# Extra zero matmuls on TensorE during the memory-row transposes, reusing the start-up warm-up tiles

A Trainium2 kernel in Tile, reviewed for correctness before it was run.

## The reference

~~~python
import math
import jax, jax.numpy as jnp
from jax import lax
import numpy as np
D_MODEL = 1024
BATCH = 1
SEQ = 512
DEPTH = 2
MEM_LEN = 256
N_MIXERS = 2
N_LAYERS_A = (DEPTH + 1) // 2
N_LAYERS_B = DEPTH // 2
MEM_HEADS = 4
MEM_HEAD_DIM = 128
MEM_W = MEM_HEADS * MEM_HEAD_DIM
CHUNK = 128
A_WIDTH = D_MODEL
A_GROUPS = 8
A_GROUP_DIM = A_WIDTH // A_GROUPS
MLA_HEADS = 8
Q_LORA = 512
KV_LORA = 256
NOPE_DIM = 128
ROPE_DIM = 64
V_DIM = 128
QK_DIM = NOPE_DIM + ROPE_DIM
ROPE_BASE = 10000.0
Q_BLOCK = 128
N_GROUPS = 4
EXPERTS_PER_GROUP = 8
N_EXPERTS = N_GROUPS * EXPERTS_PER_GROUP
TOP_K = 2
EXPERT_FF = 256
TOKEN_BLOCK = 2048
EPS = 1e-6
kernel_name = "hybrid_gmlp_mla_memory_hmoe"
def rms_norm(x, g):
    xf = x.astype(jnp.float32)
    y = xf * lax.rsqrt(jnp.mean(xf * xf, axis=-1, keepdims=True) + EPS)
    return (y * g.astype(jnp.float32)).astype(x.dtype)
def layer_norm(x, g, b):
    xf = x.astype(jnp.float32)
    mu = jnp.mean(xf, axis=-1, keepdims=True)
    var = jnp.mean(jnp.square(xf - mu), axis=-1, keepdims=True)
    y = (xf - mu) * lax.rsqrt(var + EPS)
    return (y * g.astype(jnp.float32) + b.astype(jnp.float32)).astype(x.dtype)
def rope(x, pos):
    r = x.shape[-1]
    half = r // 2
    inv = ROPE_BASE ** (-(jnp.arange(half, dtype=jnp.float32) * 2.0 / r))
    ang = pos.astype(jnp.float32)[:, :, None, None] * inv
    cos, sin = jnp.cos(ang), jnp.sin(ang)
    xf = x.astype(jnp.float32)
    x1, x2 = xf[..., :half], xf[..., half:]
    return jnp.concatenate([x1 * cos - x2 * sin, x1 * sin + x2 * cos], axis=-1).astype(x.dtype)
def causal_block_attention(q, k, v):
    b, s, h, dk = q.shape
    nb = s // Q_BLOCK
    scale = dk ** -0.5
    qb = q.reshape(b, nb, Q_BLOCK, h, dk).transpose(1, 0, 2, 3, 4)
    kpos = jnp.arange(s)
    neg = jnp.finfo(jnp.float32).min
    def one_block(args):
        i, qi = args
        sc = jnp.einsum('bqhd,bkhd->bhqk', qi, k, preferred_element_type=jnp.float32) * scale
        qpos = i * Q_BLOCK + jnp.arange(Q_BLOCK)
        sc = jnp.where(kpos[None, :] <= qpos[:, None], sc, neg)
        p = jax.nn.softmax(sc, axis=-1)
        return jnp.einsum('bhqk,bkhd->bqhd', p.astype(v.dtype), v)
    out = lax.map(one_block, (jnp.arange(nb), qb))
    return out.transpose(1, 0, 2, 3, 4).reshape(b, s, h, v.shape[-1])
def memory_attention(q, mem_k, mem_v, qn_g, kn_g):
    q = rms_norm(q, qn_g)
    k = rms_norm(mem_k, kn_g)
    sc = jnp.einsum('bshd,bmhd->bhsm', q, k, preferred_element_type=jnp.float32) * (MEM_HEAD_DIM ** -0.5)
    p = jax.nn.softmax(sc, axis=-1)
    o = jnp.einsum('bhsm,bmhd->bshd', p.astype(mem_v.dtype), mem_v)
    return o.reshape(q.shape[0], q.shape[1], MEM_W)
def gmlp_mixer(h, w_in, ln_g, ln_b, w_s, b_s):
    b, s, _ = h.shape
    z = h @ w_in
    uv = jax.nn.gelu(z[..., :2 * A_WIDTH], approximate=False)
    u, v = uv[..., :A_WIDTH], uv[..., A_WIDTH:]
    q_mem = z[..., 2 * A_WIDTH:].reshape(b, s, MEM_HEADS, MEM_HEAD_DIM)
    v = layer_norm(v, ln_g, ln_b)
    vc = v.reshape(b, s // CHUNK, CHUNK, A_GROUPS, A_GROUP_DIM)
    causal = jnp.tril(jnp.ones((CHUNK, CHUNK), dtype=bool))
    w = jnp.where(causal[None], w_s, jnp.zeros((), w_s.dtype))
    mixed = jnp.einsum('gts,bnsgc->bntgc', w, vc) + b_s.T[None, None, :, :, None]
    return u * mixed.reshape(b, s, A_WIDTH), q_mem
def mla_mixer(h, positions, w_in, q_norm_g, kv_norm_g, w_q_up, w_kv_up, qn_g, kn_g):
    b, s, _ = h.shape
    z = h @ w_in
    o1 = Q_LORA
    o2 = o1 + KV_LORA
    o3 = o2 + ROPE_DIM
    cq = rms_norm(z[..., :o1], q_norm_g)
    ckv = rms_norm(z[..., o1:o2], kv_norm_g)
    k_rope = z[..., o2:o3]
    q_mem = z[..., o3:].reshape(b, s, MEM_HEADS, MEM_HEAD_DIM)
    q = (cq @ w_q_up).reshape(b, s, MLA_HEADS, QK_DIM)
    kv = (ckv @ w_kv_up).reshape(b, s, MLA_HEADS, NOPE_DIM + V_DIM)
    k_nope, v = kv[..., :NOPE_DIM], kv[..., NOPE_DIM:]
    k_rope = jnp.broadcast_to(k_rope[:, :, None, :], (b, s, MLA_HEADS, ROPE_DIM))
    k = jnp.concatenate([k_nope, k_rope], axis=-1)
    q = rms_norm(q, qn_g)
    k = rms_norm(k, kn_g)
    q = jnp.concatenate([q[..., :NOPE_DIM], rope(q[..., NOPE_DIM:], positions)], axis=-1)
    k = jnp.concatenate([k[..., :NOPE_DIM], rope(k[..., NOPE_DIM:], positions)], axis=-1)
    o = causal_block_attention(q, k, v)
    return o.reshape(b, s, MLA_HEADS * V_DIM), q_mem
def hierarchical_moe(h, w_group, b_group, w_expert, b_expert, w_gate, w_up, w_down):
    b, s, d = h.shape
    t = h.reshape(-1, d)
    n = t.shape[0]
    g_prob = jax.nn.softmax((t @ w_group).astype(jnp.float32) + b_group.astype(jnp.float32), axis=-1)
    g_idx = jnp.argmax(g_prob, axis=-1)
    g_w = jnp.take_along_axis(g_prob, g_idx[:, None], axis=-1)
    e_logits = ((t @ w_expert).astype(jnp.float32) + b_expert.astype(jnp.float32))
    e_logits = e_logits.reshape(n, N_GROUPS, EXPERTS_PER_GROUP)
    e_sel = jnp.take_along_axis(e_logits, g_idx[:, None, None], axis=1)[:, 0]
    e_prob = jax.nn.softmax(e_sel, axis=-1)
    top_w, top_i = lax.top_k(e_prob, TOP_K)
    top_w = top_w / jnp.sum(top_w, axis=-1, keepdims=True)
    expert_id = g_idx[:, None] * EXPERTS_PER_GROUP + top_i
    weights = g_w * top_w
    combine = jnp.sum(jax.nn.one_hot(expert_id, N_EXPERTS, dtype=jnp.float32) * weights[..., None], axis=1)
    tb = math.gcd(n, TOKEN_BLOCK)
    nb = n // tb
    def expert_block(args):
        xb, cb = args
        gate = jnp.einsum('td,edf->tef', xb, w_gate)
        up = jnp.einsum('td,edf->tef', xb, w_up)
        act = jax.nn.silu(gate) * up * cb[..., None].astype(xb.dtype)
        return jnp.einsum('tef,efd->td', act, w_down)
    y = lax.map(expert_block, (t.reshape(nb, tb, d), combine.reshape(nb, tb, N_EXPERTS)))
    return y.reshape(b, s, d)
def setup_inputs(seed: int = 0) -> dict:
    key = jax.random.key(seed)
    ks = iter(jax.random.split(key, 40))
    f32 = jnp.float32
    def nrm(shape, scale):
        return jax.random.normal(next(ks), shape, f32) * scale
    def gain(shape):
        return 1.0 + 0.05 * jax.random.normal(next(ks), shape, f32)
    D = D_MODEL
    a_in = 2 * A_WIDTH + MEM_W
    a_out = A_WIDTH + MEM_W
    b_in = Q_LORA + KV_LORA + ROPE_DIM + MEM_W
    b_out = MLA_HEADS * V_DIM + MEM_W
    x = jax.random.normal(next(ks), (BATCH, SEQ, D), f32)
    mem = jax.random.normal(next(ks), (BATCH, MEM_LEN, D), f32)
    offsets = jax.random.randint(next(ks), (BATCH, 1), 0, 4096, dtype=jnp.int32)
    positions = offsets + jnp.arange(SEQ, dtype=jnp.int32)[None, :]
    return {
        "x": x,
        "mem": mem,
        "positions": positions,
        "mem_norm_g": gain((D,)),
        "w_mem_kv": nrm((D, 2 * MEM_W), D ** -0.5),
        "mem_qn_g": gain((DEPTH, MEM_HEAD_DIM)),
        "mem_kn_g": gain((DEPTH, MEM_HEAD_DIM)),
        "norm1_g": gain((DEPTH, D)),
        "norm2_g": gain((DEPTH, D)),
        "a_w_in": nrm((N_LAYERS_A, D, a_in), D ** -0.5),
        "a_ln_g": gain((N_LAYERS_A, A_WIDTH)),
        "a_ln_b": nrm((N_LAYERS_A, A_WIDTH), 0.02),
        "a_w_s": nrm((N_LAYERS_A, A_GROUPS, CHUNK, CHUNK), CHUNK ** -0.5),
        "a_b_s": gain((N_LAYERS_A, A_GROUPS, CHUNK)),
        "a_w_out": nrm((N_LAYERS_A, a_out, D), a_out ** -0.5),
        "b_w_in": nrm((N_LAYERS_B, D, b_in), D ** -0.5),
        "b_q_norm_g": gain((N_LAYERS_B, Q_LORA)),
        "b_kv_norm_g": gain((N_LAYERS_B, KV_LORA)),
        "b_w_q_up": nrm((N_LAYERS_B, Q_LORA, MLA_HEADS * QK_DIM), Q_LORA ** -0.5),
        "b_w_kv_up": nrm((N_LAYERS_B, KV_LORA, MLA_HEADS * (NOPE_DIM + V_DIM)), KV_LORA ** -0.5),
        "b_qn_g": gain((N_LAYERS_B, QK_DIM)),
        "b_kn_g": gain((N_LAYERS_B, QK_DIM)),
        "b_w_out": nrm((N_LAYERS_B, b_out, D), b_out ** -0.5),
        "moe_w_group": nrm((DEPTH, D, N_GROUPS), D ** -0.5),
        "moe_b_group": nrm((DEPTH, N_GROUPS), 0.01),
        "moe_w_expert": nrm((DEPTH, D, N_EXPERTS), D ** -0.5),
        "moe_b_expert": nrm((DEPTH, N_EXPERTS), 0.01),
        "moe_w_gate": nrm((DEPTH, N_EXPERTS, D, EXPERT_FF), D ** -0.5),
        "moe_w_up": nrm((DEPTH, N_EXPERTS, D, EXPERT_FF), D ** -0.5),
        "moe_w_down": nrm((DEPTH, N_EXPERTS, EXPERT_FF, D), EXPERT_FF ** -0.5),
    }
def reference(x, mem, positions, mem_norm_g, w_mem_kv, mem_qn_g, mem_kn_g, norm1_g, norm2_g,
              a_w_in, a_ln_g, a_ln_b, a_w_s, a_b_s, a_w_out,
              b_w_in, b_q_norm_g, b_kv_norm_g, b_w_q_up, b_w_kv_up, b_qn_g, b_kn_g, b_w_out,
              moe_w_group, moe_b_group, moe_w_expert, moe_b_expert, moe_w_gate, moe_w_up, moe_w_down):
    b = x.shape[0]
    m = mem.shape[1]
    mem_kv = rms_norm(mem, mem_norm_g) @ w_mem_kv
    mem_k = mem_kv[..., :MEM_W].reshape(b, m, MEM_HEADS, MEM_HEAD_DIM)
    mem_v = mem_kv[..., MEM_W:].reshape(b, m, MEM_HEADS, MEM_HEAD_DIM)
    for i in range(DEPTH):
        h = rms_norm(x, norm1_g[i])
        j = i // N_MIXERS
        if i % N_MIXERS == 0:
            mix, q_mem = gmlp_mixer(h, a_w_in[j], a_ln_g[j], a_ln_b[j], a_w_s[j], a_b_s[j])
            w_out = a_w_out[j]
        else:
            mix, q_mem = mla_mixer(h, positions, b_w_in[j], b_q_norm_g[j], b_kv_norm_g[j],
                                   b_w_q_up[j], b_w_kv_up[j], b_qn_g[j], b_kn_g[j])
            w_out = b_w_out[j]
        mem_out = memory_attention(q_mem, mem_k, mem_v, mem_qn_g[i], mem_kn_g[i])
        x = x + jnp.concatenate([mix, mem_out], axis=-1) @ w_out
        x = x + hierarchical_moe(rms_norm(x, norm2_g[i]), moe_w_group[i], moe_b_group[i],
                                 moe_w_expert[i], moe_b_expert[i], moe_w_gate[i],
                                 moe_w_up[i], moe_w_down[i])
    return x
_drawn_inputs = setup_inputs
def setup_inputs(seed=0):
    import zlib
    import numpy as np
    out = dict(_drawn_inputs(seed))
    spreads = {}
    factors = {'mem_norm_g': 3.658,
     'mem_qn_g': 3.913,
     'mem_kn_g': 5.099,
     'a_ln_b': 2.887,
     'b_q_norm_g': 6.228,
     'b_kv_norm_g': 3.19,
     'b_qn_g': 5.131,
     'b_kn_g': 4.851,
     'moe_b_group': 5.88,
     'moe_b_expert': 4.064}
    for name, (base, spread) in spreads.items():
        noise = np.random.default_rng([zlib.crc32(name.encode()), seed]).standard_normal(out[name].shape)
        drawn = base * np.exp(spread * noise) if base else spread * noise
        out[name] = __import__('jax').numpy.asarray(drawn.astype(out[name].dtype))
    for name, factor in factors.items():
        out[name] = (out[name] * factor).astype(out[name].dtype)
    return out
~~~

## The kernel before

This version passed the check below.

Parts that the change does not touch are left out, as marked.

~~~python
import math
from contextlib import ExitStack
import concourse.bass as bass
import concourse.tile as tile
from concourse import mybir
from concourse.bass import ds
from concourse.masks import make_identity, make_upper_triangular
F32 = mybir.dt.float32
FR = mybir.dt.float32r
BF = mybir.dt.bfloat16
F16 = mybir.dt.float16
I32 = mybir.dt.int32
U32 = mybir.dt.uint32
AF = mybir.ActivationFunctionType
ALU = mybir.AluOpType
AX = mybir.AxisListType
ENG = mybir.EngineType
EPS = 1e-6
S, D, NT, CAP = 512, 1024, 4, 64
NEG = -1.0e30
INV_FREQ = [
    1.0, 0.7498942017555237, 0.5623413324356079, 0.4216965138912201, 0.3162277638912201,
# ... lines 23 to 30 left out
UN = []
RK, RV = {3: [0]}, {1: [1], 2: [2], 3: [3]}
WARM = 7
FT = ([0,1],[2],[3])
def flat(ap):
    return ap.rearrange("p a b -> p (a b)")
class Kern:
    NU = 39
    AHEAD = 3
    SA = 3
    def __init__(self, tc, ctx, args):
        self.tc, self.nc, self.a, self.ctx = tc, tc.nc, args, ctx
        self.n = 0
        pool = lambda name, bufs, **kw: ctx.enter_context(tc.tile_pool(name=name, bufs=bufs, **kw))
# ... lines 45 to 59 left out
    def unit(self, shape, dt=F32, name="u"):
        n_ = self.nm(name)
        return self.U.tile([128] + list(shape), dt, tag="u", name=n_)
    def bank(self, shape, name="ps", p=128, dt=F32):
        return self.ps.tile([p] + list(shape), dt, tag="ps", name=self.nm(name))
    def k4(self, shape, dt=F32, name="k4"):
        return self.tmp.tile([128] + list(shape), dt, tag="k4", name=self.nm(name), bufs=4)
    def k2(self, shape, dt=F32, name="k2"):
        return self.tmp.tile([128] + list(shape), dt, tag="k2", name=self.nm(name), bufs=3)
    def k1(self, shape, dt=F32, name="k1"):
        return self.tmp.tile([128] + list(shape), dt, tag="k1", name=self.nm(name), bufs=5)
    def t(self, shape, dt=F32, tag="t", bufs=2, p=128):
        return self.tmp.tile([p] + list(shape), dt, tag=tag, name=self.nm(tag), bufs=bufs)
    def s(self, shape, dt=F32, tag=None, bufs=None, p=128):
        n = 1
        for v in shape:
            n *= v
        tag = tag or f"s{n}{dt}"
        return self.sm.tile([p] + list(shape), dt, tag=tag, name=self.nm(tag), bufs=bufs)
    def const(self, shape, dt=F32, name="c", p=128):
        n = self.nm(name)
        return self.cst.tile([p] + list(shape), dt, tag=n, name=n)
    def gate(self, inst, after):
        if inst is not None and after is not None:
            self.tc.add_manual_dep(
                inst.ins, after.ins.name,
                mybir.DependencyInfo(mybir.DependencyClass.NoSync, mybir.DependencyReason.DATA),
                reason="memory order")
    def mm3(self, out, A, B, first, last):
        mm = self.nc.tensor.matmul
        mm(out, A[0], B[0], start=first, stop=False)
        mm(out, A[0], B[1], start=False, stop=False)
        self.last_mm = mm(out, A[1], B[0], start=False, stop=last)
    def mm3s(self, items, first, last):
        for i, (x, y) in enumerate(((0, 0), (1, 0), (0, 1))):
            for out, A, B in items:
                self.last_mm = self.nc.tensor.matmul(out, A[x], B[y], start=first and i == 0, stop=last and i == 2)
    def tr(self, out, in_):
        k = in_.shape[0]
        self.last_mm = self.nc.tensor.transpose(out, in_, self.ident[:k, :k])
    def split(self, hi, lo, src, after=None):
        self.gate(self.nc.scalar.copy(hi, src), after)
        return self.nc.vector.tensor_sub(lo, src, hi.bitcast(F32))
    def split_scaled(self, hi, lo, src, scale):
        self.nc.scalar.mul(hi, src, scale)
        return self.nc.vector.scalar_tensor_tensor(
            out=lo, in0=src, scalar=scale, in1=hi.bitcast(F32), op0=ALU.mult, op1=ALU.subtract)
    def sumsq(self, src, out):
        n = src.free_size()
        junk = self.t([512], BF, "junk", 1)[:, :n]
        if len(src.shape) == 3:
            junk = junk.rearrange("p (a b) -> p a b", a=src.shape[1])
        return self.nc.scalar.activation(junk, src, AF.Square, accum_out=out)
    def rstd(self, ss, n, out=None, eps=EPS):
        w = ss.free_size()
        ms = self.s([w])
        self.nc.gpsimd.tensor_scalar(ms, ss, 1.0 / n, eps, op0=ALU.mult, op1=ALU.add)
        r = out if out is not None else self.s([w])
        self.nc.gpsimd.tensor_tensor(out=r, in0=ms, in1=self.mhalf[:, 0:w], op=ALU.pow)
        return r
    def row_scale(self, src, t, out=None, after=None):
        ss, h = self.s([1]), self.s([2])
        r = out if out is not None else self.s([1], tag=f"r_{t}", bufs=2)
        for i in range(2):
            self.gate(self.sumsq(src[:, i * 512:i * 512 + 512], h[:, i:i + 1]), after)
        self.nc.gpsimd.tensor_scalar(ss, h[:, 0:1], h[:, 1:2], None, op0=ALU.add)
        self.rstd(ss, D, out=r)
        if out is not None:
            return r
        e = self.s([1], tag=f"e_{t}", bufs=2)
        self.nc.gpsimd.tensor_scalar(e, ss, EPS / D, EPS * EPS, op0=ALU.mult, op1=ALU.add)
        return r, e
    def gain(self, i, k):
        if i < 0:
            return self.G0[:, k % 4, k // 4:k // 4 + 1]
        return self.G[:, k % 4, 2 * i + k // 4:2 * i + k // 4 + 1]
    def bload(self, dst, row, eng=None):
        (eng or self.nc.gpsimd).dma_start(dst, row.partition_broadcast(128))
        return dst
    def add(self, view, shape, gain=None):
        self.pending.append((view, shape, gain))
    def _load(self):
        i = self.loaded
        if i >= len(self.pending):
            return
        view, shape, _ = self.pending[i]
        raw = self.unit(shape, F32, "wr")
        d = self.nc.sync.dma_start(raw, view)
        if 0 <= i - self.AHEAD < len(self.splits):
            self.gate(d, self.splits[i - self.AHEAD][2])
        self.raws.append(raw)
        self.loaded += 1
    def _split(self, gated=True, later=None):
        i = self.split_upto
        if i >= len(self.pending):
            return
        while self.loaded <= i:
            self._load()
        raw, (_, shape, gain) = self.raws[i], self.pending[i]
        hi, lo = self.unit(shape, FR, "wh"), self.unit(shape, FR, "wl")
        f = flat if len(shape) == 2 else (lambda a: a)
        if gain is None:
            parts = [(f(hi), f(lo), f(raw), None)]
        else:
            parts = [(hi[:, j], lo[:, j], raw[:, j], self.gain(gain[0], gain[1] + j)) for j in range(shape[0])]
        for h, l, r, g in parts:
            a = self.nc.scalar.copy(h, r) if g is None else self.nc.scalar.mul(h, r, g)
            if gated and i > self.SA and self.marks:
                self.gate(a, self.marks[min(i - 1 - self.SA, len(self.marks) - 1)])
        self.last_hi = a
        def lows():
            for h, l, r, g in parts:
                if g is None:
                    b = self.nc.vector.tensor_sub(l, r, h.bitcast(F32))
                else:
                    b = self.nc.vector.scalar_tensor_tensor(out=l, in0=r, scalar=g, in1=h.bitcast(F32), op0=ALU.mult,
                                                            op1=ALU.subtract)
            self.splits[i][2] = b
        self.splits.append([hi, lo, None])
        if later is None:
            lows()
        else:
            later.append(lows)
        self.split_upto += 1
        while self.loaded < min(len(self.pending), i + 1 + self.AHEAD):
            self._load()
    def get(self):
        i = self.used
        while self.split_upto <= i:
            self._split()
        while self.split_upto <= min(i + self.SA, len(self.pending) - 1):
            self._split()
        self.used += 1
        return self.splits[i][0], self.splits[i][1]
    def done(self):
        self.marks.append(self.last_mm)
    def xload(self, layer, e, parts=range(6)):
        a, eng = self.a, self.nc.sync
        gu = [a[name][layer, ds(e, 1)].rearrange("o (a p j) f -> p a (o j) f", a=2, j=4)
              for name in ("moe_w_gate", "moe_w_up")]
        d = a["moe_w_down"][layer, ds(e, 1)].rearrange("o (p j) f -> p (o j) f", j=2)
        tiles = []
        for p in parts:
            w = self.unit([1024] if p > 3 else [4, 256], F32, "xw")
            eng.dma_start(w, d[:, p - 4] if p > 3 else gu[p % 2][:, p // 2])
            tiles.append(w)
        return tiles
def constants(K):
    nc, a = K.nc, K.a
    K.ident = K.const([128], F32, "ident")
    make_identity(nc, K.ident)
    z, b = K.k1([512], BF, "zero"), K.bank([512])
    nc.vector.memset(z, 0.0)
    for _ in range(WARM):
        nc.tensor.matmul(b, z[:, 0:128], z, start=True, stop=True)
    K.mhalf = K.const([4], F32, "mhalf")
    nc.vector.memset(K.mhalf, -0.5)
    K.x = [K.const([D], F32, f"x{t}") for t in range(NT)]
    K.G, K.G0, K.H = K.const([4, 8], F32, "G"), K.const([4, 2], F32, "G0"), K.const([6], F32, "H")
    nc.scalar.activation(K.s([1]), K.mhalf[:, 0:1], AF.Square)
    K.grow = K.k2([512], F32, "grow")
    nc.scalar.dma_start(K.grow[0:2], a["mem_norm_g"].rearrange("(a q) -> a q", a=2))
    K.rows, K.heads = K.k2([512], F32, "grows"), K.k1([128], F32, "hrow")
    nc.gpsimd.dma_start(K.rows[0:4], a["norm1_g"].rearrange("i (a q) -> (i a) q", a=2))
    nc.gpsimd.dma_start(K.rows[4:8], a["norm2_g"].rearrange("i (a q) -> (i a) q", a=2))
    nc.gpsimd.dma_start(K.heads[0:2], a["mem_qn_g"])
    nc.gpsimd.dma_start(K.heads[2:4], a["mem_kn_g"])
    nc.gpsimd.dma_start(K.heads[4:5], a["b_qn_g"][:, 0:128])
    nc.gpsimd.dma_start(K.heads[5:6], a["b_kn_g"][:, 0:128])
def gain_columns(K, dst, src, n):
    b = K.bank([4, n])
    v = src[0:n].rearrange("i (p j) -> i j p", j=4)
    for j in range(4):
        K.tr(b[:, j], v[:, j])
    K.nc.vector.tensor_copy(dst, b)
def mem_gain(K):
    if K.grow is not None:
        gain_columns(K, K.G0, K.grow, 2)
    K.grow = None
def gains(K):
    if K.rows is None:
        return
    gain_columns(K, K.G, K.rows, 8)
    b = K.bank([6])
    K.tr(b, K.heads[0:6])
    K.nc.vector.tensor_copy(K.H, b)
    K.rows = K.heads = None
def columns(ap, k):
    return ap.rearrange("t (a p j) -> t a j p", a=2, j=4)[:, k // 4, k % 4]
def steps(w):
    return w.rearrange("(a p j) c -> p a j c", a=2, j=4)
def transpose_rows(K, src, t, his, los, after=None):
    for q in range(2):
        b = K.bank([4, 128])
        for k in range(4):
            K.tr(b[:, k], columns(src, q * 4 + k))
        for j in range(2):
            c = slice(t * 128, t * 128 + 128)
            last = K.split(his[q * 2 + j][:, :, c], los[q * 2 + j][:, :, c], b[:, 2 * j:2 * j + 2], after)
    return last
def pair(his, los, k):
    return his[k // 2][:, k % 2], los[k // 2][:, k % 2]
def cut(op, sl):
    return op[0][:, sl], op[1][:, sl]
def ts128(t):
    return slice(t * 128, t * 128 + 128)
def mem_keys(K, row):
    nc, a = K.nc, K.a
    mh = [K.unit([2, 256], FR, "mh") for _ in range(4)]
    ml = [K.unit([2, 256], FR, "ml") for _ in range(4)]
    mem = K.a["mem"][0]
    rows = []
    for m in range(2):
        r = K.unit([D], F32, "mem")
        nc.sync.dma_start(r, mem[m * 128:(m + 1) * 128])
        rows.append(r)
    for _ in range(4):
        K._load()
    for t in range(NT):
        nc.sync.dma_start(K.x[t], a["x"][0, ts128(t)])
    for m in range(2):
        transpose_rows(K, rows[m], m, mh, ml, K.last_hi)
        if m == 0:
            mem_gain(K)
        K._split()
    scale = [K.row_scale(rows[m], m, after=K.splits[1][2]) for m in range(2)]
    acc = [K.bank([512]) for _ in range(2)]
    for kc in range(4):
        W = K.get()
        for j in range(2):
            k = kc * 2 + j
            K.mm3s([(acc[m], cut(pair(mh, ml, k), ts128(m)), pair([W[0]], [W[1]], j)) for m in range(2)], k == 0, k == 7)
        K.done()
        for t in RK.get(kc, ()):
            row(t)
    K.kT = K.unit([4, 256], F32, "kT")
    kn2 = K.unit([2, 512], F32, "kn")
    kn = [kn2[:, m].rearrange("p (h d) -> p h d", h=4) for m in range(2)]
    for m in range(2):
        ss = K.s([4])
        for h in range(4):
            K.sumsq(acc[m][:, ts128(h)], ss[:, h:h + 1])
        r = K.rstd(ss, 128, eps=scale[m][1])
        nc.vector.tensor_tensor(out=kn[m], in0=acc[m].rearrange("p (h d) -> p h d", h=4),
                                in1=r.unsqueeze(2).to_broadcast([128, 4, 128]), op=ALU.mult)
    acc = [K.bank([512]) for _ in range(2)]
    for kc in range(4):
        W = K.get()
        for j in range(2):
            k = kc * 2 + j
            for m in range(2):
                K.mm3(acc[m], cut(pair(mh, ml, k), ts128(m)), pair([W[0]], [W[1]], j), k == 0, k == 7)
        K.done()
        if kc == 0:
            gains(K)
        if kc == 2:
            for q in range(2):
                b = K.bank([2, 256])
                for j in range(2):
                    for m in range(2):
                        K.tr(b[:, j, ts128(m)], kn[m][:, 2 * q + j])
                nc.vector.tensor_copy(K.kT[:, 2 * q:2 * q + 2], b)
        for t in RV.get(kc, ()):
            row(t)
    K.vm = K.unit([2, 512], F32, "vm")
    for m in range(2):
        nc.scalar.mul(K.vm[:, m], acc[m], scale[m][0])
def save_mem(K):
    K.kT_d = K.dram.tile([128, 1024], F32, name="kT_d")
    K.vm_d = K.dram.tile([128, 1024], F32, name="vm_d")
    K.nc.gpsimd.dma_start(K.kT_d, flat(K.kT))
    K.nc.gpsimd.dma_start(K.vm_d, flat(K.vm))
def load_mem(K):
    K.kT = K.unit([4, 256], F32, "kT")
    K.vm = K.unit([2, 512], F32, "vm")
    K.nc.sync.dma_start(flat(K.kT), K.kT_d)
    K.nc.sync.dma_start(flat(K.vm), K.vm_d)
def mem_operands(K, layer):
    nc, a = K.nc, K.a
    g = K.s([1])
    nc.vector.scalar_tensor_tensor(out=g, in0=K.H[:, layer:layer + 1], scalar=128.0 ** -0.5,
                                   in1=K.H[:, 2 + layer:3 + layer], op0=ALU.mult, op1=ALU.mult)
    kh, kl = K.unit([4, 256], FR, "kh"), K.unit([4, 256], FR, "kl")
    K.split_scaled(flat(kh), flat(kl), flat(K.kT), g)
    vh, vl = K.unit([2, 512], FR, "vh"), K.unit([2, 512], FR, "vl")
    K.split(flat(vh), flat(vl), flat(K.vm))
    K.mk, K.mv = (kh, kl), (vh, vl)
def mem_scores(K, t):
    nc = K.nc
    p = K.unit([4, 256], F32, "pm")
    mx, nb, sm = K.s([4]), K.s([4]), K.s([4])
    rq = K.rq[t]
    banks = []
    for hh in range(2):
        b = K.bank([2, 256])
        for j in range(2):
            h = hh * 2 + j
            q = pair(K.qmh, K.qml, h)
            K.mm3(b[:, j], cut(q, ts128(t)), (K.mk[0][:, h], K.mk[1][:, h]), True, True)
        nc.vector.reduce_max(mx[:, 2 * hh:2 * hh + 2], b, axis=AX.X)
        banks.append(b)
    nc.vector.scalar_tensor_tensor(out=nb, in0=mx, scalar=-1.0, in1=rq, op0=ALU.mult, op1=ALU.mult)
    for h in range(4):
        nc.scalar.activation(p[:, h], banks[h // 2][:, h % 2], AF.Exp, bias=nb[:, h:h + 1],
                             scale=rq[:, h:h + 1], accum_out=sm[:, h:h + 1])
    r = K.s([4])
    nc.vector.reciprocal(r, sm)
    for h in range(4):
        nc.vector.tensor_scalar(p[:, h], p[:, h], r[:, h:h + 1], None, op0=ALU.mult)
    K.pm[t] = p
def mem_out(K, h, dst):
    nc = K.nc
    ph, pl = K.k4([2, 512], FR, "pmh"), K.k4([2, 512], FR, "pml")
    for m in range(2):
        b = K.bank([512])
        for t in range(NT):
            K.tr(b[:, ts128(t)], K.pm[t][:, h, ts128(m)])
        K.split(ph[:, m], pl[:, m], b)
    def products():
        b = K.bank([512])
        for m in range(2):
            K.mm3(b, (K.mv[0][:, m, ts128(h)], K.mv[1][:, m, ts128(h)]), (ph[:, m], pl[:, m]), m == 0, m == 1)
        nc.scalar.copy(dst, b)
    return products
def queries_evac(K, t, ps):
    ss = K.s([4])
    for h in range(4):
        K.sumsq(ps[:, ts128(h)], ss[:, h:h + 1])
    K.rq[t] = K.rstd(ss, 128, out=K.s([4], tag=f"rq{t}", bufs=2), eps=K.rx[t][1])
    if t % 2 == 0:
        K.qm2 = K.unit([2, 512], F32, "qm")
    q = K.qm2[:, t % 2]
    K.nc.vector.tensor_copy(q, ps)
    return q.rearrange("p (h d) -> p h d", h=4)
def queries_T(K, rows, h):
    if h == 0:
        K.qmh = [K.unit([2, 512], FR, "qmh") for _ in range(2)]
        K.qml = [K.unit([2, 512], FR, "qml") for _ in range(2)]
    b = K.bank([512])
    for t in range(NT):
        K.tr(b[:, ts128(t)], rows[t][:, h])
    K.split(K.qmh[h // 2][:, h % 2], K.qml[h // 2][:, h % 2], b)
class Project:
    def __init__(self, K, hh, hl, n):
        self.K, self.hh, self.hl, self.n, self.k = K, hh, hl, n, 0
    def step(self):
        K, k = self.K, self.k
        if k == 0:
            self.acc = [K.bank([self.n]) for _ in range(NT)]
        if k % 2 == 0:
            self.W = K.get()
        for t in range(NT):
            K.mm3(self.acc[t], cut(pair(self.hh, self.hl, k), ts128(t)), pair([self.W[0]], [self.W[1]], k % 2), k == 0, k == 7)
        if k % 2 == 1:
            K.done()
        self.k += 1
def project(K, hh, hl, n, between=None):
    p = Project(K, hh, hl, n)
    for k in range(8):
        p.step()
        if between and k % 2 and k // 2 in between:
            between[k // 2]()
    return p.acc
def project_rows(K, hh, hl, n, row, lows):
    acc, W = [K.bank([n]) for _ in range(NT)], K.splits[K.used:K.used + 4]
    def part(i, x, w, tiles):
        for k in range(8):
            for t in tiles:
                K.last_mm = K.nc.tensor.matmul(acc[t], pair(hh, hl, k)[x][:, ts128(t)], W[k // 2][w][:, k % 2],
                                               start=(i, k) == (0, 0), stop=(i, k) == (2, 7))
    part(0, 0, 0, FT[0])
    row(NT - 1)
    for f in lows:
        f()
    for tiles in FT[1:]:
        part(0, 0, 0, tiles)
    for i, x, w in ((1, 1, 0), (2, 0, 1)):
        for t in range(NT):
            part(i, x, w, [t])
    for _ in range(4):
# ... lines 440 to 453 left out
def w_out(K, cat, order, tail, hooks, on_rows, ahead=None):
# ... lines 455 to 463 left out
    for i, c in enumerate(body):
        op = nxt
        W = K.get()
# ... lines 467 to 497 left out
def phase_a(K, on_rows, ahead=None):
# ... lines 499 to 528 left out
    for t in range(NT):
        nc.tensor.matmul(b[:, ts128(t)], onesf, dg[t], start=True, stop=True)
    rB = K.unit([512], F32, "rB")
    nc.scalar.copy(rB, b)
# ... lines 533 to 566 left out
    def gating(g):
        b = K.bank([4, 128])
        for n in range(NT):
            nc.tensor.matmul(b[:, n], v[n][:, ts128(g)], wsT[:, g], start=True, stop=True)
        dst = cat[g].rearrange("p (n t) -> p n t", n=4)
        nc.vector.tensor_tensor(out=dst, in0=b, in1=bs[:, g].unsqueeze(1).to_broadcast([128, 4, 128]), op=ALU.add)
    def block(b0, between):
        acc = [K.bank([512]) for _ in range(4)]
        for kc in range(4):
            W = K.get()
# ... lines 577 to 595 left out
NE = 32
FIXED, LIGHT = 8, 8
SORTED = NE - FIXED
WIDTH = [2] * (FIXED // 2) + [4] * (LIGHT // 4) + [2] * ((SORTED - LIGHT) // 2)
STEPS = len(WIDTH)
GROUPS = ((0, 4), (4, 4), (8, 4), (12, STEPS - 12))
def place_of(i):
    return next((g, i - c) for g, (c, n) in enumerate(GROUPS) if i < c + n)
def moe_constants(K):
# ... lines 605 to 627 left out
    K.h2d = [K.dram.tile([S, D], F32, name=f"h2d{i}") for i in range(2)]
# ... lines 629 to 644 left out
class Route:
    BATCHES = ([0, 1], [2], [3])
# ... lines 647 to 654 left out
    def start(self, t):
        K = self.K
        K.row_scale(K.x[t], t, self.r[:, t:t + 1])
        eng = K.nc.sync if t == NT - 1 else K.nc.gpsimd
        eng.dma_start(K.h2d[self.i][ts128(t)], K.x[t])
    def turn(self, t, q):
        K = self.K
# ... lines 662 to 672 left out
    def logits(self, t, mid=None):
        K, nc = self.K, self.K.nc
        T = next(T for T in self.BATCHES if t in T)
        if t == T[0]:
            self.b = K.bank([2, 36])
        for k in range(8):
            if k == 4 and mid is not None:
                mid()
            K.last_mm = nc.tensor.matmul(self.b[:, t - T[0]], self.lg[t][:, k], K.wr[:, k],
                                         start=k == 0 and t == T[0], stop=k == 7, skip_group_check=True)
    def choose(self, t, defer=False):
        K, nc = self.K, self.K.nc
        T = next(T for T in self.BATCHES if t in T)
        if t != T[-1]:
            return
        T = slice(T[0], t + 1)
# ... lines 689 to 693 left out
        L = z_("L", [36])
# ... lines 695 to 701 left out
        if n == 1:
            v.scalar_tensor_tensor(out=f[:, 0], in0=Lg[:, 0], scalar=gm, in1=K.ramp, op0=ALU.is_equal, op1=ALU.mult)
        else:
            tt(f, Lg, bc(gm.unsqueeze(2), [n, 4]), ALU.is_equal)
            tt(f, f, ramp, ALU.mult)
# ... lines 707 to 724 left out
        def weights():
            g, eg, sg = z_("g", [4]), z_("eg", [4]), z_("sg", [])
            tt(g, Lg, bc(gm.unsqueeze(2), [n, 4]), ALU.subtract, p)
            if n == 1:
                nc.scalar.activation(eg[:, 0], g[:, 0], AF.Exp, accum_out=sg)
            else:
                nc.scalar.activation(eg, g, AF.Exp)
                v.reduce_sum(sg, eg, axis=AX.X)
# ... lines 733 to 750 left out
    def place(self, T):
# ... lines 752 to 755 left out
        for i, t in enumerate(T):
            nc.tensor.matmul(b[:, i], K.ones, K.eh, start=i == 0, stop=False, skip_group_check=True)
            for u in range(t + 1):
                nc.tensor.matmul(b[:, i], K.tri if u == t else K.ones, self.osum[:, u], start=False, stop=u == t,
                                 skip_group_check=True)
        for i, t in enumerate(T):
            for j in range(2):
                v.scalar_tensor_tensor(out=K.s([32], tag="pj", bufs=1), in0=b[:, i], scalar=1.0, in1=self.oh[:, t, j],
                                       op0=ALU.mult, op1=ALU.mult, accum_out=self.slot[:, t, j:j + 1])
    def rank(self):
# ... lines 766 to 769 left out
        for t in range(NT):
            nc.tensor.matmul(b, K.ones, self.osum[:, t], start=t == 0, stop=t == 3)
        z = K.k1([8, 32], F32, "rank")
        key, r, m, d, je = (z[:, i, 0:n] for i in range(5))
# ... lines 774 to 797 left out
    def numbers(self):
        K = self.K
# ... lines 800 to 805 left out
    def mark(self, g, t):
        K = self.K
        c, n = GROUPS[g]
        o = K.k2([2, 512], BF, "os")[:, :, 0:128 * n]
        slot = self.slot2 if g else self.slot
        for j in range(2):
            K.nc.vector.tensor_scalar(o[:, j], K.iota16[:, 0:128 * n], float(128 * c), slot[:, t, j:j + 1], op0=ALU.add,
                                      op1=ALU.is_equal)
        return o
    def begin(self, batch):
        K, T = self.K, self.BATCHES[batch]
        self.place(T)
        for t in T if batch else ():
            o, of = K.k1([128], F32, "o1"), K.k1([128], F32, "of")
            sl = self.slot[:, t]
# ... lines 821 to 827 left out
    def early(self):
# ... lines 829 to 832 left out
        for t in self.BATCHES[0]:
            for j in range(2):
                nc.tensor.matmul(b, self.o[t][:, j, 0:128], K.vals[:, t, j], start=(t, j) == (0, 0),
                                 stop=(t, j) == (1, 1))
        tok, self.idx0 = K.s([1]), K.s([1], I32, tag="idx0", bufs=1)
# ... lines 838 to 846 left out
    def carry(self, t):
        K = self.K
        if t == 2:
            self.b0 = [K.bank([512]) for _ in range(2)]
        for n in range(2):
            K.nc.tensor.matmul(self.b0[n], self.of[t], K.x[t][:, n * 512:n * 512 + 512], start=t == 2, stop=t == NT - 1)
    def carried(self):
        for n in range(2):
            x0 = self.x0[:, n * 512:n * 512 + 512]
            self.K.nc.vector.tensor_add(x0, x0, self.b0[n])
    def fill(self, c, t, o):
        K = self.K
        for j in range(2):
            for q in range(c.shape[1]):
                K.last_mm = K.nc.tensor.matmul(c[:, q], o[:, j, ts128(q)], K.vals[:, t, j],
                                               start=(t, j, q) == (0, 0, 0), stop=(t, j) == (3, 1),
                                               skip_group_check=True)
    def slots(self, c):
        K, nc = self.K, self.K.nc
# ... lines 866 to 877 left out
    def group(self, g, part):
        T = (2 * part, 2 * part + 1)
# ... lines 880 to 886 left out
MID = (2, 5)
def moe(K, layer, R, X, nxt, on_rows, soon):
# ... lines 889 to 892 left out
    def gather(i):
        g, c = place_of(i)
        xg[i] = K.k4([D], F32, "xg")
        if i < 3:
            zeros(K, xg[i])
        else:
            K.gate(nc.gpsimd.memset(xg[i], 0.0), K.last_mm)
        nc.gpsimd.indirect_dma_start(
# ... lines 901 to 913 left out
    def tiles_of(i):
        w = 128 // WIDTH[i]
        return [(slice(h * w, h * w + w), {"tile_position": (0, h * w)} if w == 32 else {}) for h in range(WIDTH[i])]
    def gate_up(i, xT, between={}):
        b = K.bank([2, 256])
        for k in range(8):
            if k in between:
                between[k]()
            for u in range(2):
                for h, (c, tp) in enumerate(tiles_of(i)):
                    nc.tensor.matmul(b[c, u], xT[:, k, c], X[i][h][k // 4 * 2 + u][:, k % 4], start=k == 0 and u == 0,
                                     stop=k == 7, skip_group_check=True, **tp)
        s = K.k1([256], F32, "silu")
        g, c = place_of(i)
# ... lines 928 to 940 left out
    def down(i, aT):
        bs = [K.bank([512]) for _ in range(2)]
        for n in range(2):
            for j in range(2):
                for h, (c, tp) in enumerate(tiles_of(i)):
                    nc.tensor.matmul(bs[n][c], aT[:, j, c], X[i][h][4 + j][:, n * 512:n * 512 + 512],
                                     start=j == 0, stop=j == 1, skip_group_check=True, **tp)
        yh, yl = K.k4([1024], FR, "yh"), K.k4([1024], FR, "yl")
        for n in range(2):
# ... lines 950 to 954 left out
    def scatter(b, t, n, y, first, last):
        yh, yl, cm = y
        sl = slice(n * 512, n * 512 + 512)
        nc.tensor.matmul(b, cm[:, ts128(t)], yh[:, sl], start=first, stop=False)
        K.last_mm = nc.tensor.matmul(b, cm[:, ts128(t)], yl[:, sl], start=False, stop=last)
    def combine(y, tiles, begun=None, after=None):
        for t in tiles:
            for n in range(2):
                b = begun[t, n] if begun else K.bank([512])
                sl = slice(n * 512, n * 512 + 512)
                scatter(b, t, n, y, begun is None, True)
                v.tensor_add(K.x[t][:, sl], K.x[t][:, sl], b)
                if after is not None:
                    after(t, n)
    begun = {}
    def begin(t, n):
        begun[t, n] = K.bank([512])
        scatter(begun[t, n], t, n, old, True, False)
    gather(1)
    xT = turn(0, None, (0,))
# ... lines 975 to 995 left out
    for i in range(2, STEPS):
        g, part = next(((g, i - c + 4) for g, (c, n) in enumerate(GROUPS) if g > 1 and 0 <= i - c + 4 < 2), (0, 0))
        fills = R.group(g, part) if g else None
        last = i == STEPS - 1
        a = gate_up(i, xT, {MID[t]: lambda t=t: combine(y, [t]) for t in range(2)} if last else {})
        if fills is not None:
            fills()
        old = y
        if last:
# ... lines 1005 to 1007 left out
            begin(3, 0)
        else:
            combine(old, range(NT))
            aT = act_T(a)
# ... lines 1012 to 1024 left out
NH = 8
TWO_PI = 2.0 * math.pi
MAGIC = 12582912.0
# ... lines 1028 to 1035 left out
def rope_tables(K):
# ... lines 1037 to 1064 left out
    for name in ("b_qn_g", "b_kn_g"):
        g = K.s([64], tag="rg", bufs=1)
        K.bload(g, a[name][0, 128:192])
        C, T = tab[:, 2 * len(out)], tab[:, 2 * len(out) + 1]
        C, T = (z.rearrange("p (t d) -> p t d", t=4) for z in (C, T))
# ... lines 1070 to 1084 left out
NW = 0
FIRST = "x x x x T0 T2 x T1 T3 x s1 x s2 x e s3 y y c2 y s0 c3 y y c0 y y m2 y m0 m1 f o2 o0 d0 c1 m3 q0 o1 q1 d2 q2 q3 d1 o3 Q0 v0 v1 d3 v2 Q1 v3 n0 Q2 n1 K0 K1 K2"
LAST = "q2 S3 q3 S2 Q0 P03 v0 v1 P13 Q2 Q1 v2 S1 v3 S0 K0 K1 K2 t3 P01 t2 P11 p03 P02 P12 t1 P00 p13 P10 t0 A0 p02 A1 p11 p00 p01 p12 p10 a0 a1"
ORDER = "q2 S3 S2 q3 S1 P03 Q0 P13 v0 S0 Q1 P12 v1 P02 v2 P01 n0 P00 v3 P10 n1 P11 A0 K0 Q2 K2 A1 K1"
# ... lines 1089 to 1140 left out
def phase_c(K, on_rows, ahead=None, st=None):
# ... lines 1142 to 1157 left out
    X, Y = Project(K, hh, hl, 512), Project(K, hh, hl, 320)
# ... lines 1159 to 1205 left out
    class Pair:
# ... lines 1207 to 1256 left out
        def turn(self, what, c):
# ... lines 1258 to 1267 left out
            elif what == "k":
                K.split_scaled(nh[:, c], nl[:, c], b, gg)
            else:
                K.split(nh[:, c], nl[:, c], b)
        def score(self, t):
# ... lines 1273 to 1275 left out
            L = t * 128 + 128
            N = max(L, 256)
            Q, KK = self.qT, self.kT
            bs = [K.bank([512]) for _ in range(2)]
            for j in range(2):
                K.mm3(bs[j][:, 0:N], (Q[0][:, j, ts128(t)], Q[1][:, j, ts128(t)]), (KK[0][:, j, 0:N], KK[1][:, j, 0:N]),
                      True, False)
            for x, y in ((0, 0), (0, 1), (1, 0)):
                for j in range(2):
                    r = slice(j * 64, j * 64 + 64)
                    nc.tensor.matmul(bs[j][:, 0:N], Q[2][r, x, ts128(t)], KK[2][r, y, 0:N], start=False, stop=False)
            for j in range(2):
                K.last_mm = nc.tensor.matmul(bs[j][:, ts128(t)], identb, mask, start=False, stop=True)
            for j in range(2):
                p, b = self.probs(j, t), bs[j]
                nm, nb, sm, r = K.s([1]), K.s([1]), K.s([1]), K.s([1])
                v.tensor_reduce(nm, b[:, 0:L], axis=AX.X, op=ALU.max, negate=True)
                s1 = self.sc[t][:, j:j + 1]
                v.tensor_mul(nb, nm, s1)
# ... lines 1295 to 1302 left out
        def probs_T(self, j, kt):
# ... lines 1304 to 1314 left out
            if kt == 2:
                d = m[:, 0], m[:, 1]
            else:
                o = {0: 0, 1: 512, 3: 896}[kt]
                d = h[:, o:o + n], l[:, o:o + n]
# ... lines 1320 to 1329 left out
    P = [Pair(i) for i in range(4)]
# ... lines 1331 to 1350 left out
def dense_moe(K, layer, R, on_rows):
    nc, a = K.nc, K.a
    v = nc.vector
    cd = K.dram.tile([NE, S], F32, name=K.nm("comb"))
# ... lines 1355 to 1369 left out
    with K.tc.For_i(0, NE, 1) as e:
        W = []
# ... lines 1372 to 1383 left out
        with K.tc.manual_schedule(engines={ENG.PE}):
            for t in range(NT):
                b = K.bank([2, 256])
                for q in range(2):
                    for k in range(8):
                        nc.tensor.matmul(b[:, q], hT[t][:, k], W[(k // 4) * 2 + q][:, k % 4], start=k == 0, stop=k == 7)
                s = K.k1([256], F32, "silu")
                nc.scalar.activation(s, b[:, 0], AF.Silu, scale=r[t])
# ... lines 1392 to 1399 left out
                for n in range(2):
                    sl = slice(n * 512, n * 512 + 512)
                    b = K.bank([512])
                    for j in range(2):
                        nc.tensor.matmul(b, aT[:, j], W[4 + j][:, sl], start=j == 0, stop=j == 1)
                    v.tensor_add(K.x[t][:, sl], K.x[t][:, sl], b)
    if on_rows is not None:
        for t in range(NT):
            on_rows(t)
def build(tc, ctx, args, out):
    nc = tc.nc
    K = Kern(tc, ctx, args)
    P = K.NU // 6
    manual = lambda: tc.manual_schedule(engines={ENG.PE, ENG.SP, ENG.Pool})
    def store(t, n=None):
        sl = slice(0, D) if n is None else slice(n * 512, n * 512 + 512)
        eng = nc.scalar if n == 1 else nc.sync
        eng.dma_start(out[0, ts128(t), sl], K.x[t][:, sl])
    def routed(layer, phase, ahead=None, rest=None, keep=False):
        R = Route(K, layer, keep)
# ... lines 1420 to 1436 left out
        def last():
            b = K.bank([512])
            def busy(n):
                for _ in range(n):
                    nc.tensor.matmul(b, K.iota16[:, 0:128], K.iota16, start=True, stop=True)
            for q in range(2):
                R.turn(NT - 1, q)
            busy(2)
            R.logits(NT - 1, lambda: R.begin(1))
            R.choose(NT - 1, True)
            busy(2)
            R.carry(2)
# ... lines 1449 to 1460 left out
    def sparse(layer, phase, on_last, soon=lambda part: None):
        X = {}
# ... lines 1463 to 1467 left out
        R = routed(layer, phase, ahead, rest)
        R.g0 = R.slots(R.c0)
        nc.scalar.activation(K.s([1]), R.ex[:, 0:1], AF.Silu)
        W = {i: [X[2 * i], X[2 * i + 1]] for i in range(P // 2)}
        state = {"units": 0}
        def loads():
            rank = 0
            for i in range(P // 2, STEPS):
                if i < FIXED // 2:
                    ids = [2 * i, 2 * i + 1]
                else:
                    ids = [R.expert(rank + h) for h in range(WIDTH[i])]
                    rank += WIDTH[i]
# ... lines 1481 to 1495 left out
    def dense(layer, phase, on_last):
        with manual():
            if layer == 0:
                route_weights(K, 0)
            R = routed(layer, phase, keep=True)
# ... lines 1501 to 1530 left out
_INS = ['x', 'mem', 'positions', 'mem_norm_g', 'w_mem_kv', 'mem_qn_g', 'mem_kn_g', 'norm1_g', 'norm2_g',
# ... lines 1532 to 1534 left out
_OUTS = [((1, 512, 1024), 'float32')]
def kernel(**inputs):
# ... lines 1537 to 1543 left out
    for name in _INS:
        a = _np.ascontiguousarray(inputs[name])
        arrays[f"in_{name}_dram"] = a
        args[name] = nc.dram_tensor(f"in_{name}_dram", a.shape, _mybir.dt.from_np(a.dtype), kind="ExternalInput").ap()
    shape, dtype = _OUTS[0]
    out = nc.dram_tensor("out_0_dram", shape, _mybir.dt.from_np(_np.dtype(dtype)), kind="ExternalOutput").ap()
# ... lines 1550 to 1555 left out
~~~

## The change

The change keeps TensorE busy while the memory rows are transposed and split, so that its clock does not fall back to half rate before the key and value projections. It remembers the zero operand and the PSUM bank of the start-up warm-up in `K.idle`. It then issues three more zero matmuls into that bank after the first memory tile's transposes and two after the second's. The products are never read, so no result depends on them.

~~~diff
--- before.py
+++ after.py
@@ -211,8 +211,9 @@
     z, b = K.k1([512], BF, "zero"), K.bank([512])
     nc.vector.memset(z, 0.0)
     for _ in range(WARM):
         nc.tensor.matmul(b, z[:, 0:128], z, start=True, stop=True)
+    K.idle = z, b
     K.mhalf = K.const([4], F32, "mhalf")
     nc.vector.memset(K.mhalf, -0.5)
     K.x = [K.const([D], F32, f"x{t}") for t in range(NT)]
     K.G, K.G0, K.H = K.const([4, 8], F32, "G"), K.const([4, 2], F32, "G0"), K.const([6], F32, "H")
@@ -280,8 +281,11 @@
     for m in range(2):
         transpose_rows(K, rows[m], m, mh, ml, K.last_hi)
         if m == 0:
             mem_gain(K)
+        z, b = K.idle
+        for _ in range(3 if m == 0 else 2):
+            nc.tensor.matmul(b, z[:, 0:128], z, start=True, stop=True)
         K._split()
     scale = [K.row_scale(rows[m], m, after=K.splits[1][2]) for m in range(2)]
     acc = [K.bank([512]) for _ in range(2)]
     for kc in range(4):
~~~

## The check

The check is the build for the chip, then a run in the instruction-level simulator with its race detector on. The run must end, and the outputs must be finite and agree with the reference within bounds. The ways it can end:

A. it passes
B. a data race: two accesses to the same memory (SBUF, PSUM or DRAM) that nothing orders, a PSUM bank conflict among them
C. a semaphore race: a wait that different increments can meet, or an increment or clear that is not ordered with a wait and can change what the wait sees
D. deadlock or hang: instructions wait on each other for ever, whether the build finds the cycle, the simulator stops, or the run times out
E. NaN or inf turns up in an output or on the way
F. wrong values: finite, but they differ from the reference by more than the check allows
G. a read of memory that was never written or still holds another tile's data, or an access out of bounds
H. the build refuses the kernel: no space, an operand or instruction that the hardware rules do not allow, or a check of the builder such as low-precision accumulation
I. the chip stops the program with an error

## The review, before the run

**Values and operands.** The new matmuls repeat the warm-up call exactly: `nc.tensor.matmul(b, z[:, 0:128], z, start=True, stop=True)`. The operands are bf16 with K=128, M=128 and N=512, and the output is one full fp32 bank. `z` is cleared by `nc.vector.memset(z, 0.0)`. Nobody reads `b`, so no number changes.

`K.last_mm` and `K.marks` are not touched, so the gates keep their targets. The local name `b` is assigned again before its later use at `kc == 2`. These points are safe.

**Accumulation flags.** `b` is `K.bank([512])`, a whole bank. The PSUM page says that a start flag clears written-bits over the bank. No other group shares this bank while the tile holds it, so that is safe.

**Races and semaphores.** Only TensorE writes `b`, in order. `z` has one writer, and Tile orders the reads after it. The next owner of either slot waits for the release. No hand-written semaphore is added.

**Lifetime, first call of `mem_keys`.** The visible banks up to the last new matmul are:
- 1 for the warm-up
- 2 for the m=0 transposes
- 1 for `mem_gain`
- 2 for the m=1 transposes

That makes six. The two `acc` banks follow after it. In `k1` (bufs=5) only `z` and `K.heads` are visible. A single call therefore fits.

**Lifetime, later calls.** This place deserves the least trust. `mem_gain` tests `if K.grow is not None` and then sets `K.grow = None`. `gains` returns when `K.rows is None`. `mem_gain` has one visible caller, at m == 0, so its guard is only useful if `mem_keys` is traced more than once.

The rest of the code agrees with a second call. There is a `sparse` path with limited slots per expert and a `dense` path. `dense` takes its own `phase` and calls `route_weights(K, 0)` for layer 0. `mem_keys` also reloads `K.x` from DRAM. A fallback that starts again at `phase_a` would call `mem_keys` a second time, while `constants` has run only once.

The start-up tiles are guarded against this second trace, but `K.idle` is not. A tile's release depends on all of its accessors. If the second `mem_keys` also writes `b` and reads `z`, both slots stay taken from start-up through the whole sparse pass. That happens whether or not the fallback is ever taken at run time. PSUM then has 7 free banks instead of 8, and `k1` has 4 slots instead of 5.

**Does anything need all eight banks?** `w_out` loops `for i, c in enumerate(body)` with one `W = K.get()` and one operand `op = nxt` per chunk. The output is 512 by 1024 fp32, which is four row tiles times two 512-column halves. If each weight chunk is consumed once, 4 × 2 = 8 accumulators stay open over the body. `on_rows` wants complete rows, which fits this reading.

With seven banks, the first matmul into the eighth accumulator waits for `b`. `b` waits for zero matmuls that stand later in TensorE's program order. The seven open accumulators cannot close first, because their remaining products stand behind the blocked one. That is a slot cycle, and it is found at build.

**What is not shown.** The body of `w_out`, the PSUM pool's buffer count and the end of `build` are left out. If `mem_keys` is traced once, or if the peak is seven banks, the change only costs TensorE time and passes. `k1` at four slots looks survivable from the visible uses (`silu`, `rank`, `o1`, `of`).

**Other suspicions.** There is no new SBUF or PSUM allocation. There is no unwritten read, because `z` keeps its slot as long as it has readers. There is no index or dtype change.

Chances: A 0.30, B 0.02, C 0.01, D 0.60, E 0.01, F 0.01, G 0.02, H 0.02, I 0.01.

Forecast: D

## The result

The version deadlocked.

~~~text
DeadlockException: Deadlock detected!
Tile dg_161_594 (needed by I-595, InstTensorScalarPtr from kernel.py::521) is waiting for a slot of tag 'k1' of pool 'tmp' (bufs=5); all of that tag's slots are held by dg_158_588, dg_159_590, dg_160_592, onesf_157_586, zero_2_79.
If the tiles on a line above must be live at the same time, raise bufs= for their tag or give some of them another tag.
  line 1554, in kernel: with _tile.TileContext(nc) as tc:
~~~

## The repair

A later version passed the same check. Against the failing version:

~~~diff
--- before.py
+++ after.py
@@ -276,22 +276,22 @@
         rows.append(r)
     for _ in range(4):
         K._load()
     for t in range(NT):
         nc.sync.dma_start(K.x[t], a["x"][0, ts128(t)])
     for m in range(2):
         transpose_rows(K, rows[m], m, mh, ml, K.last_hi)
         if m == 0:
             mem_gain(K)
-        z, b = K.idle
-        for _ in range(3 if m == 0 else 2):
-            nc.tensor.matmul(b, z[:, 0:128], z, start=True, stop=True)
+        for _ in range((3 if m == 0 else 2) if K.idle else 0):
+            nc.tensor.matmul(K.idle[1], K.idle[0][:, 0:128], K.idle[0], start=True, stop=True)
         K._split()
+    K.idle = None
     scale = [K.row_scale(rows[m], m, after=K.splits[1][2]) for m in range(2)]
     acc = [K.bank([512]) for _ in range(2)]
     for kc in range(4):
         W = K.get()
         for j in range(2):
             k = kc * 2 + j
             K.mm3s([(acc[m], cut(pair(mh, ml, k), ts128(m)), pair([W[0]], [W[1]], j)) for m in range(2)], k == 0, k == 7)
         K.done()
         for t in RK.get(kc, ()):
~~~

## Why

The fault is a reference taken in code that is traced once and used in code that is traced more than once. `constants` now stores `K.idle = z, b`. Every trace of `mem_keys` then runs `z, b = K.idle` and issues `nc.tensor.matmul(b, z[:, 0:128], z, start=True, stop=True)`. A tile keeps its slot until its last accessor, so a later trace of `mem_keys` stretches the life of the start-up tiles up to that trace.

That a later trace exists follows from the repair. On the first trace `K.idle` is set, so the repaired lines issue the same three and two matmuls as the failing version. The two versions differ only if `mem_keys` is traced again. The repaired version passed, so it is.

Code order, with holders and waiter:

1. `constants` writes `z`, the holder `zero_2_79`, and the first trace of `mem_keys` reads it.
2. kernel.py line 521 lies in `phase_a`: the change added four lines above it, and old line 517 falls in the stretch left out of that function. The names `onesf_157_586`, `dg_158_588`, `dg_159_590`, `dg_160_592` and the waiter `dg_161_594` are consecutive. With `NT = 4`, the four `dg` tiles are one per row tile, and the waiter is the fourth.
3. The products `nc.tensor.matmul(b[:, ts128(t)], onesf, dg[t], start=True, stop=True)` follow.
4. The later trace of `mem_keys` reads `z` for the last time.

The tag `k1` has five slots. `onesf` and four `dg` make five, which fits exactly once `z` is gone. With `z` still held there are six tiles for five slots, and the tool's line lists exactly those five holders and that waiter.

The cycle is then as follows. `dg_161_594` waits for a slot. The slot of `zero_2_79` comes free only after the zero matmuls of step 4. In the code those stand after the product that reads the fourth `dg`, and that product needs `dg_161_594`. `manual_schedule` over `ENG.PE` keeps TensorE in code order only inside its region; its use around this pass, and what keeps the later trace behind this pass, are in lines left out. The slot of `onesf` also waits for that product.

The repair has two working parts:
- `K.idle = None` after the loop ends the sharing after the first trace.
- `if K.idle else 0` makes later traces issue no zero matmuls.

The unpacking `z, b = K.idle` had to go because `None` cannot be unpacked. Writing `K.idle[1]` and `K.idle[0]` in its place is otherwise only a change of names.

The last reader of `z` now stands before the five `k1` tiles, so the slot is free in time. This is a cure: the tile's life is shortened, the PSUM bank is released with it, and the idle-filling matmuls of the first trace remain. No line of the repair is unrelated.

Three things are not settled. The lines between 521 and the products are left out, so it is not shown why the products of the first three `dg` tiles had not run and released a slot. It is not shown where the later trace is called from. Whether the held PSUM bank would also have blocked later, as in `w_out`, is open, since the tool reports only `k1`. Raising the `bufs` of `k1`, which the tool offers for tiles that must be live at the same time, is not run and would leave both start-up tiles held.

## On a chip

The build stops while it allocates slots, in `with _tile.TileContext(nc) as tc:`, so no program exists that could reach a chip. The shortage does not look like mere strictness of the checker: six tiles asked for five slots, and the slots of `zero_2_79` and `onesf_157_586` could come free only after work that stood behind the waiter. Why the first three `dg` slots had not come free is not shown. This rests on the tool message and the code; no run on a chip is shown.

## The review in hindsight

The review named the right letter and the right cause. The deciding step was to read the guards `if K.grow is not None` and `if K.rows is None` as signs that `mem_keys` is traced again. It then saw that "The start-up tiles are guarded against this second trace, but `K.idle` is not", and counted both slots as held through the first pass.

The flaw is in where it expected the cycle. It worked out eight accumulators in `w_out` and set the other pool aside with "`k1` at four slots looks survivable from the visible uses (`silu`, `rank`, `o1`, `of`)". The tool reported `k1`, and nothing shown confirms the eight-bank argument.

The tag of `onesf` and `dg` is in lines left out, so the review could not have known it. The visible loop over `NT` with operands `onesf` and `dg[t]` did show a set of up to five tiles of unknown tag, and `k1` has exactly five slots. That set belonged on the list as an open risk instead of being passed over.

## What to carry to other kernels

When a change stores a pool tile on a long-lived object and reads it from a function, count how many times that function is traced, because the last trace that uses the tile sets its life. Guards such as `is not None` followed by a reset to `None` suggest that a function is traced again; check then whether a new shared tile needs the same guard. For every tag whose slot is now held longer, compare its `bufs` with the largest set of its tiles live together; a tag that fitted exactly has no slot to spare.
